# Instruction ordering mode for the whole hybrid attention, gated-MLP and GLA step kernel

A Trainium2 kernel in Tile, reviewed for correctness before it was run.

## The reference

~~~python
import math
import jax, jax.numpy as jnp
from jax import lax
import numpy as np
D_MODEL = 1024
BATCH = 1
SEQ = 2048
DEPTH = 1
DEC_BATCH = 8
DEC_SEQ = 1
PAST_LEN = 2048
PAGE_SIZE = 128
D_A = 512
HD_A = 64
H_A = D_A // HD_A
KV_A = 2
G_A = H_A // KV_A
WINDOW = 128
N_BUCKETS = 32
MAX_DIST = 128
D_B = 512
H_B = 8
DH_B = D_B // H_B
CHUNK_B = 128
D_C = 512
H_C = 4
DK_TOT = D_C // 2
DK_C = DK_TOT // H_C
DV_C = D_C // H_C
GLA_RANK = 16
GLA_TAU = 16.0
GLA_CHUNK = 64
D_MIX = D_A + D_B + D_C
EPS = 1e-6
NEG = -1e30
SPLITS = [D_A, KV_A * HD_A, KV_A * HD_A, D_A,
          D_B, D_B, D_B,
          DK_TOT, DK_TOT, D_C, D_C, GLA_RANK]
D_IN = sum(SPLITS)
kernel_name = "hymba_swa_gmlp_gla_step"
def rmsnorm(x, g):
    xf = x.astype(jnp.float32)
    y = xf * lax.rsqrt(jnp.mean(xf * xf, axis=-1, keepdims=True) + EPS)
    return (y * g.astype(jnp.float32)).astype(x.dtype)
def t5_bucket(dist):
    n = np.maximum(dist, 0)
    max_exact = N_BUCKETS // 2
    large = max_exact + (np.log(np.maximum(n, 1) / max_exact) / np.log(MAX_DIST / max_exact)
                         * (N_BUCKETS - max_exact)).astype(np.int32)
    large = np.minimum(large, N_BUCKETS - 1)
    return np.where(n < max_exact, n, large).astype(np.int32)
def rel_bias_lookup(rel_bias, dist):
    b = jnp.take(rel_bias.astype(jnp.float32), jnp.asarray(t5_bucket(dist)), axis=0)
    return jnp.moveaxis(b, -1, 0).reshape(KV_A, G_A, *dist.shape)
def attend_sinks(q, k, v, bias, mask, sink):
    logits = jnp.einsum('...qkgd,...skd->...kgqs', q, k).astype(jnp.float32) * (HD_A ** -0.5)
    logits = jnp.where(mask, logits + bias, NEG)
    s = sink.astype(jnp.float32).reshape(KV_A, G_A)[:, :, None]
    lse = jnp.logaddexp(jax.nn.logsumexp(logits, axis=-1), s)
    p = jnp.exp(logits - lse[..., None])
    return jnp.einsum('...kgqs,...skd->...qkgd', p.astype(v.dtype), v)
def swa_prompt(q, k, v, rel_bias, sink):
    B, S = q.shape[:2]
    nb = S // WINDOW
    qb = q.reshape(B, nb, WINDOW, KV_A, G_A, HD_A)
    pad = ((0, 0), (WINDOW, 0), (0, 0), (0, 0))
    kb = jnp.pad(k, pad).reshape(B, nb + 1, WINDOW, KV_A, HD_A)
    vb = jnp.pad(v, pad).reshape(B, nb + 1, WINDOW, KV_A, HD_A)
    keys = jnp.concatenate([kb[:, :-1], kb[:, 1:]], axis=2)
    vals = jnp.concatenate([vb[:, :-1], vb[:, 1:]], axis=2)
    i = np.arange(WINDOW)[:, None]
    j = np.arange(2 * WINDOW)[None, :]
    dist = i + WINDOW - j
    band = (dist >= 0) & (dist < WINDOW)
    kpos = np.arange(nb)[:, None, None] * WINDOW + j[None] - WINDOW
    mask = (band[None] & (kpos >= 0))[:, None, None]
    o = attend_sinks(qb, keys, vals, rel_bias_lookup(rel_bias, dist), mask, sink)
    return o.reshape(B, S, D_A)
def swa_sample(q, k, v, buf_k, buf_v, rel_bias, sink):
    Bd, T = q.shape[:2]
    Wb = buf_k.shape[1]
    keys = jnp.concatenate([buf_k.astype(k.dtype), k], axis=1)
    vals = jnp.concatenate([buf_v.astype(v.dtype), v], axis=1)
    dist = np.arange(T)[:, None] + Wb - np.arange(Wb + T)[None, :]
    mask = (dist >= 0) & (dist < WINDOW)
    o = attend_sinks(q.reshape(Bd, T, KV_A, G_A, HD_A), keys, vals,
                     rel_bias_lookup(rel_bias, dist), mask, sink)
    return o.reshape(Bd, T, D_A), keys[:, T:], vals[:, T:]
def chunk_mlp(u, v_raw, w_s, b_s, ln_g, ln_b):
    B, T = u.shape[:2]
    L = CHUNK_B if T % CHUNK_B == 0 else T
    nc = T // L
    vf = v_raw.astype(jnp.float32)
    mu = jnp.mean(vf, axis=-1, keepdims=True)
    var = jnp.mean(jnp.square(vf - mu), axis=-1, keepdims=True)
    vn = (vf - mu) * lax.rsqrt(var + EPS) * ln_g.astype(jnp.float32) + ln_b.astype(jnp.float32)
    wm = jnp.where(np.tril(np.ones((L, L), bool)), w_s[:, :L, :L].astype(jnp.float32), 0.0)
    mix = jnp.einsum('hij,bcjhd->bcihd', wm, vn.reshape(B, nc, L, H_B, DH_B))
    mix = mix + b_s[:, :L].astype(jnp.float32).T[:, :, None]
    out = u.astype(jnp.float32) * mix.reshape(B, T, D_B)
    return out.astype(u.dtype), vn.astype(u.dtype)
def gla(q, k, v, log_a, s0):
    B, T = q.shape[:2]
    L = math.gcd(T, GLA_CHUNK)
    nc = T // L
    f = lambda t, d: t.astype(jnp.float32).reshape(B, nc, L, H_C, d)
    q = f(q, DK_C) * (DK_C ** -0.5)
    k = f(k, DK_C)
    v = f(v, DV_C)
    b = jnp.cumsum(f(log_a, DK_C), axis=2)
    q_dec = q * jnp.exp(b)
    k_inv = k * jnp.exp(-b)
    causal = np.tril(np.ones((L, L), bool))
    att = jnp.where(causal, jnp.einsum('bnqhd,bnshd->bnhqs', q_dec, k_inv), 0.0)
    o = jnp.einsum('bnhqs,bnshv->bnqhv', att, v)
    b_last = b[:, :, -1]
    k_dec = k * jnp.exp(b_last[:, :, None] - b)
    dS = jnp.einsum('bnshd,bnshv->bnhdv', k_dec, v)
    def step(S, xs):
        a, d = xs
        return a[..., None] * S + d, S
    S_fin, S_prev = lax.scan(step, s0.astype(jnp.float32),
                             (jnp.moveaxis(jnp.exp(b_last), 1, 0), jnp.moveaxis(dS, 1, 0)))
    o = o + jnp.einsum('bnqhd,nbhdv->bnqhv', q_dec, S_prev)
    return o.reshape(B, T, H_C, DV_C), S_fin
def layer(x, g_norm, w_in_l, w_out_l, sink_l, sw_l, sb_l, ln_g_l, ln_b_l, wup_l, bup_l, gn_l,
          rel_bias, buf_k, buf_v, s0):
    B, T = x.shape[:2]
    h = rmsnorm(x, g_norm)
    proj = h @ w_in_l
    offs = [int(o) for o in np.cumsum(SPLITS)[:-1]]
    (qa, ka, va, ga, ub, vb, gb, qc, kc, vc, gc, lr) = jnp.split(proj, offs, axis=-1)
    ka = ka.reshape(B, T, KV_A, HD_A)
    va = va.reshape(B, T, KV_A, HD_A)
    if buf_k is None:
        ya = swa_prompt(qa, ka, va, rel_bias, sink_l)
        wb = min(WINDOW, T)
        new_k, new_v = ka[:, T - wb:], va[:, T - wb:]
    else:
        ya, new_k, new_v = swa_sample(qa, ka, va, buf_k, buf_v, rel_bias, sink_l)
    yb, v_rows = chunk_mlp(ub, vb, sw_l, sb_l, ln_g_l, ln_b_l)
    log_a = jax.nn.log_sigmoid((lr @ wup_l + bup_l).astype(jnp.float32)) / GLA_TAU
    oc, S_fin = gla(qc, kc, vc, log_a, s0)
    oc = oc * lax.rsqrt(jnp.mean(oc * oc, axis=-1, keepdims=True) + EPS)
    yc = (oc * gn_l.astype(jnp.float32).reshape(H_C, DV_C)).reshape(B, T, D_C).astype(x.dtype)
    y = jnp.concatenate([ya * jax.nn.silu(ga), yb * jax.nn.silu(gb), yc * jax.nn.silu(gc)], axis=-1)
    x = x + (y @ w_out_l).astype(x.dtype)
    return x, new_k, new_v, S_fin.astype(x.dtype), v_rows
def setup_inputs(seed: int = 0) -> dict:
    key = jax.random.key(seed)
    ks = jax.random.split(key, 20)
    nrm = lambda k, shape, s: jax.random.normal(k, shape, jnp.float32) * s
    wb = min(WINDOW, PAST_LEN)
    return {
        "x_prompt": nrm(ks[0], (BATCH, SEQ, D_MODEL), 1.0),
        "x_sample": nrm(ks[1], (DEC_BATCH, DEC_SEQ, D_MODEL), 1.0),
        "state_swa_k": nrm(ks[2], (DEPTH, DEC_BATCH, wb, KV_A, HD_A), 1.0),
        "state_swa_v": nrm(ks[3], (DEPTH, DEC_BATCH, wb, KV_A, HD_A), 1.0),
        "state_gla": nrm(ks[4], (DEPTH, DEC_BATCH, H_C, DK_C, DV_C), 0.5),
        "rel_bias": nrm(ks[5], (N_BUCKETS, H_A), 0.5),
        "norm_g": 1.0 + nrm(ks[6], (DEPTH, D_MODEL), 0.01),
        "w_in": nrm(ks[7], (DEPTH, D_MODEL, D_IN), D_MODEL ** -0.5),
        "sinks": nrm(ks[8], (DEPTH, H_A), 0.5),
        "spatial_w": nrm(ks[9], (DEPTH, H_B, CHUNK_B, CHUNK_B), 0.5 * CHUNK_B ** -0.5),
        "spatial_b": 1.0 + nrm(ks[10], (DEPTH, H_B, CHUNK_B), 0.01),
        "chunk_ln_g": 1.0 + nrm(ks[11], (DEPTH, D_B), 0.01),
        "chunk_ln_b": nrm(ks[12], (DEPTH, D_B), 0.01),
        "gla_w_up": nrm(ks[13], (DEPTH, GLA_RANK, DK_TOT), GLA_RANK ** -0.5),
        "gla_b_up": nrm(ks[14], (DEPTH, DK_TOT), 0.1),
        "gla_norm_g": 1.0 + nrm(ks[15], (DEPTH, D_C), 0.01),
        "w_out": nrm(ks[16], (DEPTH, D_MIX, D_MODEL), 0.5 * D_MIX ** -0.5),
        "final_norm_g": 1.0 + nrm(ks[17], (D_MODEL,), 0.01),
    }
def reference(x_prompt, x_sample, state_swa_k, state_swa_v, state_gla, rel_bias, norm_g, w_in, sinks,
              spatial_w, spatial_b, chunk_ln_g, chunk_ln_b, gla_w_up, gla_b_up, gla_norm_g, w_out,
              final_norm_g):
    xp, xs = x_prompt, x_sample
    s0_prompt = jnp.zeros((xp.shape[0], H_C, DK_C, DV_C), jnp.float32)
    kp_l, vp_l, sp_l, ks_l, vs_l, ss_l, cv_l = [], [], [], [], [], [], []
    for l in range(DEPTH):
        w = (norm_g[l], w_in[l], w_out[l], sinks[l], spatial_w[l], spatial_b[l], chunk_ln_g[l],
             chunk_ln_b[l], gla_w_up[l], gla_b_up[l], gla_norm_g[l], rel_bias)
        xp, kp, vp, sp, _ = layer(xp, *w, None, None, s0_prompt)
        xs, k_s, v_s, s_s, cv = layer(xs, *w, state_swa_k[l], state_swa_v[l], state_gla[l])
        kp_l.append(kp); vp_l.append(vp); sp_l.append(sp)
        ks_l.append(k_s); vs_l.append(v_s); ss_l.append(s_s); cv_l.append(cv)
    y_prompt = rmsnorm(xp, final_norm_g)
    y_sample = rmsnorm(xs, final_norm_g)
    return (y_prompt, y_sample, jnp.stack(kp_l), jnp.stack(vp_l), jnp.stack(sp_l),
            jnp.stack(ks_l), jnp.stack(vs_l), jnp.stack(ss_l), jnp.stack(cv_l))
_first_inputs = setup_inputs
def setup_inputs(seed=0):
    import zlib
    import numpy as np
    out = dict(_first_inputs(seed))
    spreads = {}
    factors = {}
    for name, (base, spread) in spreads.items():
        noise = np.random.default_rng([zlib.crc32(name.encode()), seed]).standard_normal(out[name].shape)
        drawn = base * np.exp(spread * noise) if base else spread * noise
        out[name] = __import__('jax').numpy.asarray(drawn.astype(out[name].dtype))
    for name, factor in factors.items():
        out[name] = (out[name] * factor).astype(out[name].dtype)
    return out
_narrow_inputs = setup_inputs
def setup_inputs(seed=0):
    out = dict(_narrow_inputs(seed))
    wider = {'rel_bias': 5.22,
     'norm_g': 4.22,
     'sinks': 12.0,
     'spatial_b': 12.0,
     'chunk_ln_g': 6.11,
     'chunk_ln_b': 6.46,
     'gla_norm_g': 12.0,
     'final_norm_g': 6.47}
    for name, times in wider.items():
        mean = out[name].mean()
        out[name] = (mean + times * (out[name] - mean)).astype(out[name].dtype)
    return out
_drawn_inputs = setup_inputs
def setup_inputs(seed=0):
    import zlib
    import numpy as np
    out = dict(_drawn_inputs(seed))
    spreads = {}
    factors = {'sinks': 3.231, 'spatial_b': 2.815, 'gla_norm_g': 2.68}
    for name, (base, spread) in spreads.items():
        noise = np.random.default_rng([zlib.crc32(name.encode()), seed]).standard_normal(out[name].shape)
        drawn = base * np.exp(spread * noise) if base else spread * noise
        out[name] = __import__('jax').numpy.asarray(drawn.astype(out[name].dtype))
    for name, factor in factors.items():
        out[name] = (out[name] * factor).astype(out[name].dtype)
    return out
~~~

## The kernel before

This version passed the check below.

Parts that the change does not touch are left out, as marked.

~~~python
import bisect
import math
from contextlib import ExitStack
import concourse.bass as bass
import concourse.tile as tile
from concourse import mybir
from concourse._compat import with_exitstack
from concourse.masks import make_identity
F32 = mybir.dt.float32
F16 = mybir.dt.float16
BF16 = mybir.dt.bfloat16
I32 = mybir.dt.int32
U32 = mybir.dt.uint32
AF = mybir.ActivationFunctionType
ALU = mybir.AluOpType
AX = mybir.AxisListType
PSUM = bass.MemoryType.PSUM
DRAM = bass.MemoryType.DRAM
SEQ = 2048
NB = 8
DM = 1024
DMIX = 1536
EPS = 1e-6
NCH = 8
CT = SEQ // NCH
NTILE = SEQ // 128
QS = 2.0 ** -15
PBIAS = 14.0 * math.log(2.0)
ETAB = 384
OFF = {}
# ... lines 31 to 35 left out
DIN = _o
@with_exitstack
def hybrid_step_kernel(ctx: ExitStack, tc: tile.TileContext, I, O):
    nc = tc.nc
    V, S, G, PE, SP = nc.vector, nc.scalar, nc.gpsimd, nc.tensor, nc.sync
    cst = ctx.enter_context(tc.tile_pool(name="cst", bufs=1))
    sm = ctx.enter_context(tc.tile_pool(name="sm", bufs=4))
    hp_ = ctx.enter_context(tc.tile_pool(name="hT", bufs=8))
    sl_ = ctx.enter_context(tc.tile_pool(name="slot", bufs=4))
    one = ctx.enter_context(tc.tile_pool(name="one", bufs=1))
    wk = ctx.enter_context(tc.tile_pool(name="wk", bufs=2))
    psp = ctx.enter_context(tc.tile_pool(name="psp", bufs=4, space=PSUM))
    psm = ctx.enter_context(tc.tile_pool(name="psm", bufs=4, space=PSUM))
    dr = ctx.enter_context(tc.tile_pool(name="dr", bufs=1, space=DRAM))
    cnt = [0]
    ONE = ("sinkc", "selc", "sw0", "sla", "slx", "sqd", "ski", "spr")
    TWO = ()
    VTB = 7
    FLD = 2.0
    MA0, MAD, MAS, MAP = 17, 6.5, 2.5, 21
    HT0, HTD, HTL = 22, 11, 18
    WB = {"pha": 1, "phb": 1, "yy": 6}
# ... lines 58 to 60 left out
    def small(shape, dt=F32, tag=None):
# ... lines 62 to 64 left out
        return sm.tile(shape, dt, tag=tag or f"sm{w}", name=nm("sm"), bufs=1 if tag in ONE else 2 if tag in TWO else 8 if w <= 16 else 4)
    def pbank():
        return psp.tile([128, 512], F32, tag="pp", name=nm("pp"))
    def mbank():
        return psm.tile([128, 512], F32, tag="mx", name=nm("mx"))
    def hbuf(shape, dt):
        return hp_.tile(shape, dt, tag="hT", name=nm("hb"))
    def slot(shape, dt):
        return sl_.tile(shape, dt, tag="slot", name=nm("sl"))
    def w4(tag, shape, dt=F32):
        return wk.tile(shape, dt, tag=tag, name=nm(tag), bufs=WB.get(tag, 2))
    y_d = dr.tile([SEQ + NB, DMIX], F32, name="y_d")
    e_d = dr.tile([8, ETAB], F32, name="e_d")
    hs_d = dr.tile([16, DM], F16, name="hs_d")
    ys_d = dr.tile([16, DMIX], F16, name="ys_d")
    sp_d = dr.tile([NB, DIN], F32, name="sp_d")
# ... lines 81 to 84 left out
    ident = cst.tile([128, 128], F32, name="ident")
    ones = cst.tile([128, 128], F32, name="ones")
    upm = cst.tile([128, 128], F32, name="upm")
    gcol = cst.tile([128, 8], F32, name="gcol")
    gmax2 = cst.tile([128, 1], F32, name="gmax2")
    sinkb = cst.tile([128, 8], F32, name="sinkb")
    hs = cst.tile([128, 8, 32], F16, name="hs")
    selg = cst.tile([128, 8], F32, name="selg")
    LR = cst.tile([128, NTILE, 16], F32, name="LR")
    invs = cst.tile([128, 16], F32, name="invs")
    scal = cst.tile([128, 16], F32, name="scal")
    bup = cst.tile([128, 2], F32, name="bup")
    CHB = {1: 10, 2: 3, 4: 4}
    def chain(p, n):
        t = sm.tile([p, 8 * n], F32, tag=f"ch{n}", name=nm("ch"), bufs=CHB[n])
# ... lines 100 to 122 left out
    SL = {}
    LOADP = {}
    INVI = {}
    def prep_slice(name, idx, cols, stage, dst, nload=1):
# ... lines 127 to 153 left out
        def sq2():
            acc = st["acc"]
            ps = mbank()
            PE.matmul(ps[:, 0:4], ones, acc, start=True, stop=True)
            ch = chain(128, 1)
            V.tensor_reduce(out=ch[5], in_=ps[:, 0:4], axis=AX.X, op=ALU.add)
# ... lines 160 to 162 left out
            gs = sm.tile([128, 8], F32, tag="gs", name=nm("gs"), bufs=3)
# ... lines 164 to 188 left out
    def dst_one(n):
        return lambda: one.tile([128, 2, 8, n], F16, tag="s1", name=nm("s1"))
# ... lines 191 to 218 left out
    def hs_prep():
# ... lines 220 to 225 left out
        h16 = sm.tile([128, 8, 16], F16, tag="h16", name="h16", bufs=1)
# ... lines 227 to 231 left out
    EV = []
# ... lines 233 to 240 left out
    COST = {"unit_va": 24 * 144, "unit_k": 24 * CT, "unit_q": 24 * CT, "unit_qkc": 24 * CT, "unit_f": 36 * 512}
    PASSES = ((0, 0), (0, 1), (1, 0))
# ... lines 243 to 263 left out
    scolA = cst.tile([128, 4, 8], F32, name="scolA")
    scolC = cst.tile([128, 4, 8], F32, name="scolC")
    slr = cst.tile([16, 8], F32, name="slr")
# ... lines 267 to 270 left out
    def sample_proj(name, n, outs, keep=None):
# ... lines 272 to 278 left out
        if keep is not None or m:
            p2 = mbank()
            cols = range(n // 128) if keep is not None else ()
            for ct in cols:
                PE.matmul(p2[:, ct * 8:ct * 8 + 8], part[:, ct * 128:(ct + 1) * 128], selg, start=True, stop=True)
            if keep is not None:
                V.tensor_copy(out=keep.rearrange("p a b -> p (a b)"), in_=p2[:, 0:32])
            if m:
                PE.matmul(p2[:m, 32:40], part[:, n - m:n], selg, start=True, stop=True)
                V.tensor_copy(out=slr, in_=p2[:m, 32:40])
        if outs:
            p3 = mbank()
            nf = n - m
            PE.matmul(p3[:8, :nf], selg, part[:, :nf], start=True, stop=True)
            row = w4("yy", [8, 512])
            S.copy(row[:, :nf], p3[:8, :nf])
            for a, b, off in outs:
                SP.dma_start(out=sp_d[:, off:off + b - a], in_=row[:, a:b])
    BM = {}
    def startup_consts():
# ... lines 299 to 301 left out
        gm = small([128, 1])
        V.tensor_reduce(out=gm, in_=gcol, axis=AX.X, op=ALU.max, apply_absolute_value=True)
        ps = mbank()
        PE.matmul(ps[:1, 0:128], gm, ident, start=True, stop=True)
        m1 = small([1, 1])
        V.tensor_reduce(out=m1, in_=ps[:1, 0:128], axis=AX.X, op=ALU.max)
        ps2 = mbank()
        PE.matmul(ps2[:, 0:1], ones[0:1, :], m1, start=True, stop=True)
        g1 = small([128, 1])
        V.tensor_copy(out=g1, in_=ps2[:, 0:1])
        V.scalar_tensor_tensor(out=gmax2, in0=g1, scalar=2.0, in1=g1, op0=ALU.mult, op1=ALU.mult)
    lc = {}
    def lc_load():
# ... lines 315 to 317 left out
        relx = sm.tile([33, 8], F32, tag="relx", name="relx", bufs=1)
# ... lines 319 to 325 left out
    def lc_bias():
        ps = mbank()
        PE.matmul(ps[:8, :ETAB], lc["relx"], lc["oh"], start=True, stop=True)
        et = w4("yy", [8, ETAB])
        V.tensor_copy(out=et, in_=ps[:8, :ETAB])
        SP.dma_start(out=e_d, in_=et)
        BM["t"] = one.tile([128, 8, 256], F32, tag="bm", name="BM")
# ... lines 333 to 336 left out
    def lc_bm(half):
        def f():
            for q in range(2):
                ps = mbank()
                PE.matmul(ps, lc["fl"], lc[half][:, 2 * q:2 * q + 2, :].rearrange("p a b -> p (a b)"),
                          start=True, stop=True)
                V.tensor_scalar(out=BM["t"][:, half * 4 + 2 * q:half * 4 + 2 * q + 2, :].rearrange("p a b -> p (a b)"),
                                in0=ps, scalar1=rS, scalar2=-3e38, op0=ALU.mult, op1=ALU.max)
# ... lines 345 to 385 left out
    def unit_va(c, j):
        def f():
            t = 2 * c + j
            ps = mm_tok("A1", 128, 144, c, j)
            vt = sm.tile([128, 2, 2, 64], F16, tag="vt", name=nm("vt"), bufs=VTB)
# ... lines 391 to 424 left out
    def a_scores(n, hb):
        def f():
            c, j = divmod(n, 2)
            W = 256 if n else 128
            ko = j * 128 + (256 - W)
            L = w4("Lp", [128, 4, W])
# ... lines 431 to 446 left out
    def a_soft(n, hb):
        def f():
            L = ast[n, hb]["L"]
# ... lines 450 to 471 left out
    def a_split(n, hb):
        def f():
            st = ast[n, hb]
            L = st["L"]
            W = 256 if n else 128
            P = [w4("pha", [128, 4, W], F16), w4("phb", [128, 4, W], F16)]
# ... lines 478 to 481 left out
            if hb == 0:
                rc = sm.tile([128, 8], F32, tag="rc", name=nm("rc"), bufs=3)
# ... lines 484 to 489 left out
            PT = w4("pt", [128, 2, nt, 128], F16)
# ... lines 491 to 494 left out
    def a_pv(n, hb):
        def f():
# ... lines 497 to 499 left out
            PT = ast[n, hb]["PT"]
# ... lines 501 to 519 left out
    def consts_B():
        t = one.tile([128, 2048], F32, tag="bm", name="phB")
# ... lines 522 to 524 left out
        wsT["bs"] = sm.tile([128, 8], F32, tag="bs", name="bs", bufs=1)
# ... lines 526 to 581 left out
    def b_mix(c, hb):
        def f():
# ... lines 584 to 587 left out
            for i in range(4):
                h = 4 * hb + i
                PE.matmul(pv[:, i, :], wsT["w"][:, h, :], vf[c][:, :, h * 64:(h + 1) * 64], start=True, stop=True)
            t = w4("yy", [128, 4, 128])
            V.tensor_tensor(out=t, in0=pv, in1=wsT["bs"][:, 4 * hb:4 * hb + 4].unsqueeze(2).to_broadcast([128, 4, 128]),
# ... lines 593 to 605 left out
    Bm = cst.tile([128, 2, 16], F32, name="Bm")
    Bl = cst.tile([128, 2, 16], F32, name="Bl")
    Fs = cst.tile([128, 2, 16], F32, name="Fs")
    c0 = {}
    wup = []
    def load_wup():
        for hp in range(2):
            t = sm.tile([16, 128], F32, tag="vt", name=nm("wup"), bufs=VTB)
# ... lines 614 to 623 left out
        wst = sm.tile([96, 256], BF16, tag="vt", name="wst", bufs=VTB)
# ... lines 625 to 627 left out
        idb = sm.tile([128, 128], BF16, tag="vt", name="idb", bufs=VTB)
        gl["idb"] = idb
        V.tensor_copy(out=idb, in_=ident)
    def c0_up(g):
        def f():
# ... lines 633 to 652 left out
            for hp in range(2):
                ps = mbank()
                PE.matmul(ps, gl["wst"][:, hp * 128:(hp + 1) * 128], lrT, start=True, stop=True)
                V.tensor_scalar(out=bh[g][hp], in0=ps, scalar1=bup[:, hp:hp + 1], scalar2=None, op0=ALU.add)
        return f
# ... lines 658 to 683 left out
    def alloc_C():
        s1f = one.tile([128, 2176], F32, tag="s1", name="s1c")
# ... lines 686 to 689 left out
    def consts_C():
        t = one.tile([128, 2048], F32, tag="bm", name="phC")
# ... lines 692 to 741 left out
    def c_att(c, j):
        def f():
            sl = slice(j * 128, (j + 1) * 128)
            att = gl["att"][j]
            for par in range(2):
# ... lines 747 to 749 left out
                for hp in range(2):
                    PE.matmul(pv[:, hp, :], QKc[c][rows, 1, hp, sl], QKc[c][rows, 0, hp, sl], start=True, stop=True)
                V.copy_predicated(out=att.rearrange("p (a b) c -> p b a c", b=2)[:, par],
                                  mask=upm.bitcast(U32).unsqueeze(1).to_broadcast([128, 2, 128]), data=pv)
        return f
    ob = {}
    def c_out(c, j):
        def f():
# ... lines 758 to 761 left out
            for par in range(2):
                pv = mbank()[:, 0:256].rearrange("p (a b) -> p a b", a=2)
                ob[n, par] = pv
                for hp in range(2):
                    h = 2 * hp + par
                    PE.matmul(pv[:, hp, :], att[:, h, :], v[:, h * 128:(h + 1) * 128], start=(hp == 0),
                              stop=(n == 0 and hp == 1), skip_group_check=True)
            if n:
                for hp in range(2):
                    for par in range(2):
                        rows = slice(par * 64, par * 64 + 64)
                        PE.matmul(ob[n, par][:, hp, :], QKc[c][rows, 0, hp, sl], gl["Sh"][rows, hp, :],
                                  start=False, stop=(hp == 1), skip_group_check=True)
            ps = mbank()
            pd = ps[:, 0:256].rearrange("p (a b) -> p a b", a=2)
            for par in range(2):
                rows = slice(par * 64, par * 64 + 64)
                for hp in range(2):
                    h = 2 * hp + par
                    PE.matmul(pd[rows, hp, :], gl["kT"][j][:, h * 64:(h + 1) * 64], v[:, h * 128:(h + 1) * 128],
                              start=True, stop=True)
            fb = Fs[:, :, n:n + 1].to_broadcast([128, 2, 128])
            if n:
# ... lines 785 to 815 left out
    wos = cst.tile([128, 2], F32, name="wos")
    fin = {}
    def wo_sum(i):
        def f():
            st = slot([128, 4, DM], F32)
            SP.dma_start(out=st, in_=w_out[i * 512:(i + 1) * 512, :].rearrange("(k p) n -> p k n", p=128))
            if i == 0:
                fin["acc"] = sm.tile([128, 3], F32, tag="woacc", name="woacc", bufs=1)
            S.activation(out=st, in_=st, func=AF.Square, accum_out=fin["acc"][:, i:i + 1])
            if i == 2:
                ps = mbank()
                PE.matmul(ps[:, 0:3], ones, fin["acc"], start=True, stop=True)
                ch = chain(128, 1)
                V.tensor_reduce(out=ch[4], in_=ps[:, 0:3], axis=AX.X, op=ALU.add)
# ... lines 830 to 850 left out
    FT = {}
    def f_load(t):
        def f():
            F = slot([128, 4096], F32)
# ... lines 855 to 869 left out
    def f_prep(t):
        def f():
            d = FT[t]
            d["inv"] = sm.tile([128, 1], F32, tag="finv", name=nm("finv"), bufs=4)
# ... lines 874 to 960 left out
    def sA_soft():
# ... lines 962 to 965 left out
        L = small([64, 128])
# ... lines 967 to 979 left out
        P = small([64, 128])
# ... lines 981 to 1028 left out
    def sC_la():
        ea = cst.tile([128, 2, 8], F32, name="sea")
# ... lines 1031 to 1033 left out
        for hp in range(2):
            PE.matmul(ps[:, hp * 8:hp * 8 + 8], wup[hp], slr, start=True, stop=True)
        for hp in range(2):
            V.tensor_scalar(out=xx[:, hp, :], in0=ps[:, hp * 8:hp * 8 + 8], scalar1=bup[:, hp:hp + 1], scalar2=None,
# ... lines 1038 to 1043 left out
    def sC_exp():
# ... lines 1045 to 1047 left out
        ei = cst.tile([128, 2, 8], F32, name="sei")
# ... lines 1049 to 1118 left out
    def sF_prep():
        F = slot([128, 4096], F32)
# ... lines 1121 to 1125 left out
        d["inv"] = sm.tile([NB, 1], F32, tag="sfinv", name="sfinv", bufs=1)
# ... lines 1127 to 1129 left out
        yT = sm.tile([128, 12, 16], F16, tag="ysT", name="ysT", bufs=1)
        SP.dma_start_transpose(out=yT, in_=ys_d)
        d["yT"] = sm.tile([128, 12, 32], F16, tag="ysP", name="ysP", bufs=1)
        G.memset(d["yT"], 0.0)
        G.tensor_copy(out=d["yT"][:, :, 0:16], in_=yT)
    def sF_unit():
        d = sc["F"]
        for half in range(2):
# ... lines 1138 to 1143 left out
            p2 = mbank()
            PE.matmul(p2[:8, :], selg, part, start=True, stop=True)
            V.scalar_tensor_tensor(out=d["x"][:, cs], in0=p2[:8, :], scalar=d["inv"], in1=d["x"][:, cs],
                                   op0=ALU.mult, op1=ALU.add)
# ... lines 1148 to 1166 left out
    if True:
# ... lines 1168 to 1173 left out
        prA1[0]()
        LOADP["A0"][0]()
        h_tile(0)
        prA1[1]()
        prA1[2]()
        h_tile(1)
        prA1[3]()
        prA1[4]()
        LOADP["A0"][1]()
        for f in LOADP["A0"][2:]:
            f()
        x_load(2)
        x_load(3)
        prA2[0]()
        lc_load()
        for f in prA0[1:]:
            f()
        consts_A0()
        prB = [prep_slice(f"B{i}", 3 + i, [(OFF[n], 512)], stage_slot(512), dst_slot(512))
               for i, n in enumerate(("vb", "gb", "ub"))]
        prC = [prep_slice(f"C{i}", 6 + i, [(OFF[n], 512)], stage_slot(512), dst_slot(512))
               for i, n in enumerate(("qc", "vc", "gc"))]
        def hp_steps(c):
            if c >= NCH:
                return []
            a, b = 2 * c, 2 * c + 1
            nx = [(lambda t=t: x_load(t)) for t in (a + 4, b + 4) if t < NTILE]
            return [[lambda: h_tile(a)], nx[:1], [], [lambda: h_tile(b)], nx[1:]]
        def unitsA(c):
            return [unit_va(c, 0), unit_va(c, 1), unit_k(c)] + [unit_q(c, i) for i in range(4)]
        def gatesA(c):
            return [unit_gate("A2", hgA, c, 0), unit_gate("A2", hgA, c, 1)]
        TQ, TG, TC = 15.68, 20.48, 25.92
        tg = [TQ * 2 + 5.12 * (n + 1) for n in range(4)]
        for n in range(4, NTILE):
            tg.append(2 * TQ + TG + TC * (n // 2 - 2) + TQ + 5.12 * (n % 2 + 1))
        TB = tg[-1]
        for m in range(32):
            n, hb = m // 2, m % 2
            t0 = MA0 + MAD * m
            at(t0, a_scores(n, hb))
            at(t0 + MAS, a_soft(n, hb), a_exp(n, hb, 0))
            at(t0 + 2 * MAS, a_exp(n, hb, 1))
            at(t0 + 3 * MAS, a_split(n, hb))
            at(max(t0 + MAP, tg[n] + 0.5 + hb), a_pv(n, hb))
        at(1.0, lambda: h_tile(2))
        at(2.0, lc_bias)
        at(3.0, lambda: h_tile(3))
        at(7.0, lc_bm(0))
        at(9.0, lc_bm(1))
        for t in range(4, NTILE):
            at(HT0 + HTD * (t - 4) - HTL, lambda t=t: x_load(t))
            at(HT0 + HTD * (t - 4), lambda t=t: h_tile(t))
        at(HT0 + HTD * 12, hs_prep)
        at(11.0, prA2[1])
        at(14.0, prA2[2], prA2[3])
        at(18.0, prA2[4], consts_A)
        tb = HT0 + HTD * 12 + 4
        for i, f in enumerate(LOADP["B0"] + prB[0][1:]):
            at(tb + 3 * i, f)
        tb += 24
        for i, f in enumerate(LOADP["B1"]):
            at(tb + 3 * i, f)
        tb = TB - 12
        for i, f in enumerate(prB[1][1:]):
            at(tb + 1.5 * i, f)
        ts = 2 * TQ + TG + 4 * TC + 18
        at(ts, lambda: sample_proj("A1", 272, [(0, 256, OFF["ka"])]))
        at(ts + 8, lambda: sample_proj("A0", 512, [], keep=scolA))
        at(ts + 16, lambda: sample_proj("A2", 512, [(0, 512, OFF["ga"])]))
        at(TB - 3, prB[2][0])
        for u in unitsA(0) + unitsA(1) + gatesA(0) + gatesA(1):
            u()
        for c in range(2, NCH):
            for u in unitsA(c) + gatesA(c):
                u()
        for c in range(NCH):
            units = [unit_vb(c, 0), unit_vb(c, 1), unit_gate("B1", hgB, c, 0), unit_gate("B1", hgB, c, 1),
                     unit_ub(c, 0), unit_ub(c, 1)]
            extra = []
            if c == 0:
                for f in prB[2][1:]:
                    f()
                V.tensor_scalar(out=hgB, in0=INVI["B1"], scalar1=0.5, scalar2=None, op0=ALU.mult)
                V.tensor_scalar(out=cB, in0=hgB, scalar1=INVI["B2"], scalar2=None, op0=ALU.mult)
                side = [[]] * 11 + [[consts_B]]
            else:
                side = mixB(c - 1)
            if c == 1:
                extra = spread([sA_load, sA_kT], [1, 4], 6)
            if c == 2:
                extra = spread([sA_soft, sA_pv,
                                lambda: sample_proj("B0", 512, [(0, 512, OFF["vb"])]),
                                lambda: sample_proj("B1", 512, [(0, 512, OFF["gb"])]),
                                lambda: sample_proj("B2", 512, [(0, 512, OFF["ub"])])], [0, 2, 3, 4, 5], 6)
            if c == 3:
                extra = spread([sB], [2], 6)
            if c == 4:
                extra = spread([load_wup, alloc_C, c0_up(0), c0_up(1), c0_exp(0), c0_exp(1), c0_ln((0, 1)), c0_scan(0), c0_scan(1)],
                               [0, 0, 0, 1, 2, 3, 4, 5, 5], 6)
            if c == 5:
                extra = spread([c0_up(2), c0_up(3), c0_exp(2), c0_exp(3), sC_la, c0_ln((2, 3)), sC_ln, c0_scan(2),
                                c0_scan(3), sC_exp],
                               [0, 1, 2, 2, 3, 4, 4, 5, 5, 5], 6)
            if c == 6:
                extra = spread([prC[0][0]], [3], 6)
            if c == 7:
                extra = spread(prC[0][1:] + [prC[1][0]], [1, 2, 3, 4, 4], 6)
            weave(units, merge(side, extra) or [[]])
        for c in range(NCH):
            if c == 0:
                for s in mixB(NCH - 1):
                    for f in s:
                        f()
                consts_C()
                c_exp(0)()
            units = [unit_qkc(c, 0, 0), unit_qkc(c, 0, 1), unit_qkc(c, 1, 0), unit_qkc(c, 1, 1),
                     unit_vc(c, 0), unit_vc(c, 1), unit_gc(c, 0), unit_gc(c, 1)]
            side = []
            extra = []
            if c == 0:
                def hgc():
                    V.tensor_scalar(out=hgC, in0=INVI["C2"], scalar1=0.5, scalar2=None, op0=ALU.mult)
                extra = spread(prC[1][1:] + prC[2][0:3] + [hgc] + prC[2][3:], [0, 0, 0, 1, 1, 3, 3, 3, 4, 4], 8)
            else:
                side = mixC(c - 1)
            if c + 1 < NCH:
                extra = merge(extra, spread([c_exp(c + 1)], [7], 8))
            if c == 1:
                extra = merge(extra, spread([
                    lambda: sample_proj("C0", 512, [], keep=scolC),
                    lambda: sample_proj("C1", 512, [(0, 512, OFF["vc"])]),
                    lambda: sample_proj("C2", 512, [(0, 512, OFF["gc"])])], [1, 4, 6], 8))
            if c == 2:
                extra = merge(extra, spread([sC_load], [0], 8))
            if c == 3:
                extra = merge(extra, spread([sC_mix, sC_state], [0, 2], 8))
            if c in (1, 2, 3):
                extra = merge(extra, spread([wo_sum(c - 1)], [3], 8))
            if c in (4, 5, 6):
                i = c - 4
                extra = merge(extra, spread([wo_load(i), wo_split(i, 0), wo_split(i, 1)], [0, 5, 6], 8))
            if c == 7:
                extra = merge(extra, spread([f_load(0), f_prep(0), f_load(1)], [0, 3, 6], 8))
            weave(units, merge(side, extra) or [[]])
        side = mixC(NCH - 1)
        fin_consts()
        for t in range(NTILE):
            if t + 1 < NTILE and t:
                f_prep(t + 1)()
            if t + 2 < NTILE:
                at(now[0] + FLD, f_load(t + 2))
            ex = []
            if t == 0:
                ex = side + [[f_prep(1)]]
            if t == 2:
                ex = [[sF_prep]]
            if t == 4:
                ex = [[sF_unit]]
            weave([unit_f(t, 0), unit_f(t, 1)], ex or [[]])
_INS = ['x_prompt', 'x_sample', 'state_swa_k', 'state_swa_v', 'state_gla', 'rel_bias', 'norm_g', 'w_in', 'sinks',
        'spatial_w', 'spatial_b', 'chunk_ln_g', 'chunk_ln_b', 'gla_w_up', 'gla_b_up', 'gla_norm_g', 'w_out',
        'final_norm_g']
_OUTS = [('y_prompt', (1, 2048, 1024)), ('y_sample', (8, 1, 1024)), ('swa_k_prompt', (1, 1, 128, 2, 64)),
         ('swa_v_prompt', (1, 1, 128, 2, 64)), ('gla_state_prompt', (1, 1, 4, 64, 128)),
         ('swa_k_sample', (1, 8, 128, 2, 64)), ('swa_v_sample', (1, 8, 128, 2, 64)),
         ('gla_state_sample', (1, 8, 4, 64, 128)), ('chunk_v_sample', (1, 8, 1, 512))]
def _consts():
    import numpy as np
    n = np.arange(ETAB)
    dist = 255 - n
    d = np.maximum(dist, 0)
    me = 16
    large = me + (np.log(np.maximum(d, 1) / me) / np.log(128 / me) * (32 - me)).astype(np.int32)
    large = np.minimum(large, 31)
    bucket = np.where(d < me, d, large).astype(np.int32)
    ok = (dist >= 0) & (dist < 128)
    oh = np.zeros((33, ETAB), np.float32)
    oh[bucket[ok], n[ok]] = 1.0
    oh[32, ~ok] = -1e30
    up = np.triu(np.ones((128, 128), np.float32))
    flip = np.ascontiguousarray(np.eye(128, dtype=np.float32)[::-1])
    sel = np.zeros((64, 2), np.float32)
    h = np.arange(64) % 8
    sel[h < 4, 0] = 1.0
    sel[h >= 4, 1] = 1.0
    return {"c_oh": oh, "c_up": up, "c_flip": flip, "c_sel": sel}
def kernel(**inputs):
    import numpy as np
    import concourse.bacc as bacc
    from concourse.bass_utils import run_bass_kernel_spmd
    nc = bacc.Bacc("TRN2", target_bir_lowering=False, num_devices=1)
    arrays, I, O = {}, {}, {}
    src = {name: np.ascontiguousarray(inputs[name]) for name in _INS}
    src.update(_consts())
    for name, a in src.items():
        arrays[f"in_{name}_dram"] = a
        I[name] = nc.dram_tensor(f"in_{name}_dram", a.shape, mybir.dt.from_np(a.dtype), kind="ExternalInput").ap()
    for i, (name, shape) in enumerate(_OUTS):
        O[name] = nc.dram_tensor(f"out_{i}_dram", shape, F32, kind="ExternalOutput").ap()
    with tile.TileContext(nc) as tc:
        hybrid_step_kernel(tc, I, O)
    r = run_bass_kernel_spmd(nc, [arrays], core_ids=[0])
    return tuple(r.results[0][f"out_{i}_dram"] for i in range(len(_OUTS)))
~~~

## The change

The change asks the tile context for a linear schedule, so that the instructions keep the order in which the Python code emits them. The kernel already places its work by hand with `at(...)`, `weave` and `spread` on an estimated time line. Holding that order should stop the scheduler from moving side work across engines and make the timing follow the plan. The mathematics, layouts and buffer sizes stay as they were.

~~~diff
--- before.py
+++ after.py
@@ -1370,8 +1370,8 @@
         arrays[f"in_{name}_dram"] = a
         I[name] = nc.dram_tensor(f"in_{name}_dram", a.shape, mybir.dt.from_np(a.dtype), kind="ExternalInput").ap()
     for i, (name, shape) in enumerate(_OUTS):
         O[name] = nc.dram_tensor(f"out_{i}_dram", shape, F32, kind="ExternalOutput").ap()
-    with tile.TileContext(nc) as tc:
+    with tile.TileContext(nc, linearize=True) as tc:
         hybrid_step_kernel(tc, I, O)
     r = run_bass_kernel_spmd(nc, [arrays], core_ids=[0])
     return tuple(r.results[0][f"out_{i}_dram"] for i in range(len(_OUTS)))
~~~

## The check

The check is the build for the chip, then a run in the instruction-level simulator with its race detector on. The run must end, and the outputs must be finite and agree with the reference within bounds. The ways it can end:

A. it passes
B. a data race: two accesses to the same memory (SBUF, PSUM or DRAM) that nothing orders, a PSUM bank conflict among them
C. a semaphore race: a wait that different increments can meet, or an increment or clear that is not ordered with a wait and can change what the wait sees
D. deadlock or hang: instructions wait on each other for ever, whether the build finds the cycle, the simulator stops, or the run times out
E. NaN or inf turns up in an output or on the way
F. wrong values: finite, but they differ from the reference by more than the check allows
G. a read of memory that was never written or still holds another tile's data, or an access out of bounds
H. the build refuses the kernel: no space, an operand or instruction that the hardware rules do not allow, or a check of the builder such as low-precision accumulation
I. the chip stops the program with an error

## The review, before the run

No operand, shape, dtype, address pattern or formula changes. Numerics, indices, partition limits, PSUM bank width and matmul start flags are those of a version that passed. Semaphores are still generated by the framework, and a stricter order adds edges and removes none. The risk is therefore slot allocation, because a stricter order takes away reordering that the kernel may have needed.

**The rule to test.** A tile takes its slot at its first write, and the slot comes free after all accessors of the earlier tile. Free scheduling lets a first write wait while later work that is ready goes ahead and frees the slot. In linear order the last read of the old tile must be emitted before the first write that reuses its slot. Otherwise the write waits for a read that is ordered after it. Each rotating tag must therefore fit its `bufs` in emission order.

**Checked and fitting in emission order**
- `Lp`, 2 buffers: allocated in `a_scores` at t0 and last used in `a_split` at t0+7.5. The tile two groups on comes at t0+13, so two are live at most.
- `vt`, `VTB = 7`: at chunk 2 (about 52) tiles 0 to 5 are live. At chunk 7 (about 181) tiles 10 to 15 are live. Six fit.
- `rc`, 3 buffers: allocated at t0+7.5 for even m and last used near t0+27.5. The next comes at t0+20.5 and the third at t0+33.5, so it fits.
- `slot`, 4 buffers, by the visible calls: near `TB` it appears to hold A2, B0, B1 and the B2 stage. At that point the steps look placed to fit, but the bodies are partly hidden.
- x prefetch: loads lead by 18 with a period of 11, so two are in flight.

**The doubtful place: `pt`.** `a_split` allocates `PT = w4("pt", [128, 2, nt, 128], F16)`. `WB = {"pha": 1, "phb": 1, "yy": 6}` has no entry for `pt`, so `WB.get(tag, 2)` gives 2 buffers. The reader is `a_pv`, through `PT = ast[n, hb]["PT"]`.

The emission times come from these lines:
- `at(t0 + 3 * MAS, a_split(n, hb))`, with t0 = 17 + 6.5m and 3·MAS = 7.5.
- `at(max(t0 + MAP, tg[n] + 0.5 + hb), a_pv(n, hb))`, with MAP = 21.

For group m, `a_split(m+2)` is at t0 + 13 + 7.5 = t0 + 20.5. `a_pv(m)` is no earlier than t0 + 21. The third `PT` is thus emitted half a unit before the first is read.

With real numbers, `a_split(0)` is at 24.5, `a_split(1)` at 31 and `a_split(2)` at 37.5. For m = 0, `tg[0]` = 31.36 + 5.12 = 36.48, so `a_pv(0)` is at max(38, 36.98) = 38. Events leave a time-sorted list, so popping both at one tick does not swap them. The same holds for m = 0 to 29.

Under free scheduling this is harmless. The write into `PT` for m = 2 waits, TensorE goes on to `a_pv(0)`, and the slot returns. In linear order that write waits for the release of the m = 0 tile, and the release waits for the `a_pv(0)` matmuls placed behind the write. That is a cycle over slots, and the builder finds it before any simulation.

**Remaining doubt.** Passing would require `linearize` to chain instructions only after slots and order have been chosen freely, or the elided lines after the `PT` allocation to postpone its first write beyond `a_pv(m)`. Four elided lines right after the allocation look like the transfers from `P` into `PT`. A slower serial run could also time out, which is the same class.

Races, uninitialised reads and wrong values are unlikely, since order only tightens. Least trust goes to the two `pt` buffers against `MAP = 21`.

Chances: A 17%, B 1%, C 1%, D 75%, E 0.5%, F 1%, G 1%, H 3%, I 0.5%.

Forecast: D.

## The result

The version deadlocked.

~~~text
DeadlockException: Deadlock detected!
Tile pt_367_983 (needed by I-984, InstDmaTransposeAnt from kernel.py::493) is waiting for a slot of tag 'pt' of pool 'wk' (bufs=2); all of that tag's slots are held by pt_332_770, pt_348_882.
If the tiles on a line above must be live at the same time, raise bufs= for their tag or give some of them another tag.
  line 1374, in kernel: with tile.TileContext(nc, linearize=True) as tc:
~~~

## The repair

A later version passed the same check. Against the failing version:

~~~diff
--- before.py
+++ after.py
@@ -148,19 +148,19 @@
             acc = small([128, 4])
             for ap, k0, k1 in st["sg"]:
                 for k in range(k0, k1, 2):
                     jk = st["dst"][:, 0, k:k + 2, :].bitcast(BF16)
                     S.activation(out=jk, in_=ap[:, k - k0:k - k0 + 2], func=AF.Square, accum_out=acc[:, k // 2:k // 2 + 1])
             st["acc"] = acc
         def sq2():
             acc = st["acc"]
             ps = mbank()
-            PE.matmul(ps[:, 0:4], ones, acc, start=True, stop=True)
+            tc.keep_in_program_order(PE.matmul(ps[:, 0:4], ones, acc, start=True, stop=True))
             ch = chain(128, 1)
             V.tensor_reduce(out=ch[5], in_=ps[:, 0:4], axis=AX.X, op=ALU.add)
             V.tensor_scalar(out=ch[0], in0=ch[5], scalar1=gmax2, scalar2=2e-20, op0=ALU.mult, op1=ALU.max)
             s = ch[4]
             pow2_scale(ch, 39, s, inv)
             gs = sm.tile([128, 8], F32, tag="gs", name=nm("gs"), bufs=3)
             V.tensor_scalar(out=gs, in0=gcol, scalar1=s, scalar2=None, op0=ALU.mult)
             st["gs"] = gs
         def split(a, b):
@@ -1223,46 +1223,46 @@
         at(9.0, lc_bm(1))
         for t in range(4, NTILE):
             at(HT0 + HTD * (t - 4) - HTL, lambda t=t: x_load(t))
             at(HT0 + HTD * (t - 4), lambda t=t: h_tile(t))
         at(HT0 + HTD * 12, hs_prep)
         at(11.0, prA2[1])
         at(14.0, prA2[2], prA2[3])
         at(18.0, prA2[4], consts_A)
         tb = HT0 + HTD * 12 + 4
-        for i, f in enumerate(LOADP["B0"] + prB[0][1:]):
-            at(tb + 3 * i, f)
+        for f, d in zip(LOADP["B0"] + prB[0][1:], (0, 3, 6, 9, 12, 20, 21.5, 24)):
+            at(tb + d, f)
         tb += 24
         for i, f in enumerate(LOADP["B1"]):
             at(tb + 3 * i, f)
         tb = TB - 12
-        for i, f in enumerate(prB[1][1:]):
-            at(tb + 1.5 * i, f)
+        for f, d in zip(prB[1][1:], (0, 8, 9.5, 11)):
+            at(tb + d, f)
         ts = 2 * TQ + TG + 4 * TC + 18
         at(ts, lambda: sample_proj("A1", 272, [(0, 256, OFF["ka"])]))
         at(ts + 8, lambda: sample_proj("A0", 512, [], keep=scolA))
         at(ts + 16, lambda: sample_proj("A2", 512, [(0, 512, OFF["ga"])]))
         at(TB - 3, prB[2][0])
         for u in unitsA(0) + unitsA(1) + gatesA(0) + gatesA(1):
             u()
         for c in range(2, NCH):
             for u in unitsA(c) + gatesA(c):
                 u()
         for c in range(NCH):
             units = [unit_vb(c, 0), unit_vb(c, 1), unit_gate("B1", hgB, c, 0), unit_gate("B1", hgB, c, 1),
                      unit_ub(c, 0), unit_ub(c, 1)]
             extra = []
             if c == 0:
-                for f in prB[2][1:]:
-                    f()
+                for f, d in zip(prB[2][1:], (0, 9, 10.5, 12)):
+                    at(now[0] + d, f)
                 V.tensor_scalar(out=hgB, in0=INVI["B1"], scalar1=0.5, scalar2=None, op0=ALU.mult)
-                V.tensor_scalar(out=cB, in0=hgB, scalar1=INVI["B2"], scalar2=None, op0=ALU.mult)
-                side = [[]] * 11 + [[consts_B]]
+                side = [[]] * 11 + [[lambda: V.tensor_scalar(out=cB, in0=hgB, scalar1=INVI["B2"], scalar2=None, op0=ALU.mult),
+                                     consts_B]]
             else:
                 side = mixB(c - 1)
             if c == 1:
                 extra = spread([sA_load, sA_kT], [1, 4], 6)
             if c == 2:
                 extra = spread([sA_soft, sA_pv,
                                 lambda: sample_proj("B0", 512, [(0, 512, OFF["vb"])]),
                                 lambda: sample_proj("B1", 512, [(0, 512, OFF["gb"])]),
                                 lambda: sample_proj("B2", 512, [(0, 512, OFF["ub"])])], [0, 2, 3, 4, 5], 6)
@@ -1365,13 +1365,13 @@
     nc = bacc.Bacc("TRN2", target_bir_lowering=False, num_devices=1)
     arrays, I, O = {}, {}, {}
     src = {name: np.ascontiguousarray(inputs[name]) for name in _INS}
     src.update(_consts())
     for name, a in src.items():
         arrays[f"in_{name}_dram"] = a
         I[name] = nc.dram_tensor(f"in_{name}_dram", a.shape, mybir.dt.from_np(a.dtype), kind="ExternalInput").ap()
     for i, (name, shape) in enumerate(_OUTS):
         O[name] = nc.dram_tensor(f"out_{i}_dram", shape, F32, kind="ExternalOutput").ap()
-    with tile.TileContext(nc, linearize=True) as tc:
+    with tile.TileContext(nc) as tc:
         hybrid_step_kernel(tc, I, O)
     r = run_bass_kernel_spmd(nc, [arrays], core_ids=[0])
     return tuple(r.results[0][f"out_{i}_dram"] for i in range(len(_OUTS)))
~~~

## Which parts matter

Each of these was run through the same check:

- only the part of the repair at lines 157 to 157 (from `PE.matmul(ps[:, 0:4], ones, acc, start=True, stop=True)`) of the failing version: deadlocked, as before
- only the part of the repair at lines 1232 to 1233 (from `for i, f in enumerate(LOADP["B0"] + prB[0][1:]):`) of the failing version: deadlocked, as before
- only the part of the repair at lines 1238 to 1239 (from `for i, f in enumerate(prB[1][1:]):`) of the failing version: deadlocked, as before
- only the part of the repair at lines 1255 to 1259 (from `for f in prB[2][1:]:`) of the failing version: deadlocked, as before
- only the part of the repair at lines 1374 to 1374 (from `with tile.TileContext(nc, linearize=True) as tc:`) of the failing version: passed the check

## Why

**The fault.** The only changed line is `with tile.TileContext(nc, linearize=True) as tc:`. It takes away a freedom that the tag `pt` needs. `PT = w4("pt", [128, 2, nt, 128], F16)` gets two buffers, because `WB` has no entry for `pt` and `w4` falls back on `WB.get(tag, 2)`. The tile is made in `a_split` and fetched in `a_pv` by `PT = ast[n, hb]["PT"]`.

**The waiter.** The tool names an `InstDmaTransposeAnt` at kernel.py line 493. By the markers of left-out lines, the `PT` line is 490 and lines 491 to 494 belong to `a_split`. The waiting instruction is therefore a DMA transpose in `a_split`, the first write of its `PT` tile.

**Code order, by the printed times.** With t0 = 17 + 6.5m, `a_split(m)` is set at t0 + 7.5 and `a_pv(m)` no earlier than t0 + 21. The `tg` term is below t0 + 21 for every m, so `MAP = 21` decides. Then:

- `a_split(0)` at 24.5 writes a first `PT`.
- `a_split(1)` at 31 writes a second.
- `a_split(2)` at 37.5 wants a third.
- `a_pv(0)` at 38 reads the first.
- `a_pv(1)` at 44.5 reads the second.

The third write comes 0.5 before the first reader and 7 before the second. The margin is the same for every m up to 29, since `a_split(m+2)` falls at t0 + 20.5.

**The cycle.** The two holders are written first, the waiter's first write comes next, and the holders' `a_pv` reads come last. The waiter needs a holder released. The release needs that holder's reads. In linear order those reads stand behind the waiter. This fits the message, which lists two holders and `bufs=2`. Without linear order the write can wait while the `a_pv` reads that are ready go ahead and free a slot.

**The repair.** Dropping `linearize=True` alone passed, so that line decides. It cures this deadlock, because the reads can again overtake the write. It does not make `pt` fit in program order: three tiles are still wanted against two buffers, and the kernel still relies on reordering.

The other parts have no bearing on this result:

- `tc.keep_in_program_order(...)` on the `sq2` matmul
- the new offsets for `prB[0]` and `LOADP["B0"]`
- the new offsets for `prB[1]`
- the moved `prB[2]` steps and `cB`

None of them touches `pt`, `a_split` or `a_pv`, and each alone deadlocked as before.

**If linear order were to be kept**, `"pt": 3` in `WB` should by the same arithmetic remove this cycle, or `MAP` a little below 20.5 (20 gives `a_pv(0)` at 37 against 37.5; far lower values could put an `a_pv` before its own `a_split`). Both are not run. Neither space for a third buffer nor the fit of the other tags in linear order is shown.

**Not settled.** The log does not say which m the three tiles belong to; m = 0, 1 and 2 is what the arithmetic predicts. The body of `at` is left out, so running the steps in time order is read from its use and from `import bisect`. What `linearize` does inside the framework is known only from these runs.

## On a chip

No program reached the chip, because the deadlock was raised while the kernel was being built. Code that held all the engines to that one order would wait for ever there too: the Trainium skill's page "Debugging Trainium Hangs" counts an unsatisfiable set of dependencies or semaphore waits among the usual causes of a hang. No run on a chip is shown.

## The review in hindsight

The review was right in letter, tag and mechanism. The deciding step was to set `a_split(m+2)` at t0 + 20.5 against `a_pv(m)` at t0 + 21, with the buffer count taken from the missing `pt` entry in `WB`. Working out m = 0 with `tg[0]` showed that `MAP` sets the time there; inside a `max`, `tg` could only have moved `a_pv` later, which would have widened the gap. Its guess that the hidden lines after `PT` move `P` into it fits the DMA transpose at line 493, whose source is not printed.

One step was stated more firmly than the page allows. "Events leave a time-sorted list" was given as fact, although the body of `at` is left out and only `import bisect` hints at it. With a margin of 0.5 the whole forecast hangs on that order, so it belonged among the remaining doubts.

## What to carry to other kernels

When a change forces program order on a kernel that a free scheduler has been ordering, recount every rotating tag in emission order: the last use of a tile must be emitted before the first write of the tile that reuses its slot. A kernel that passed under free scheduling is no proof that its `bufs` fit, since reordering may have hidden a shortfall. Where steps are placed by hand on a time line, compare the reader's time with the time of the writer `bufs` trips later; here 0.5 units decided it.
